# A change to a kernel

A Trainium2 kernel in Tile. Each change is traced through the code before it is run; then its result is given, and at the end why.

## The inputs

From the reference program:

~~~python
D_MODEL = 1024
BATCH = 1
SEQ = 256
DEPTH = 2
CHUNK = 64
MEM_LEN = 256
QBLOCK = 128
EPS = 1e-6
DIFF_HEADS = 4
DIFF_DK = 64
DIFF_DV = 2 * DIFF_DK
DIFF_SCALE = DIFF_DK ** -0.5
MLA_HEADS = 4
MLA_NOPE = 128
MLA_ROPE = 64
MLA_DV = 128
MLA_Q_LORA = 256
MLA_KV_LORA = 128
MLA_SCALE = (MLA_NOPE + MLA_ROPE) ** -0.5
ROPE_BASE = 10000.0
EVEN_SPLITS = (DIFF_HEADS * 2 * DIFF_DK, DIFF_HEADS * 2 * DIFF_DK, DIFF_HEADS * DIFF_DV, MLA_Q_LORA, MLA_KV_LORA, MLA_ROPE)
EVEN_IN = sum(EVEN_SPLITS)
EVEN_MIX = DIFF_HEADS * DIFF_DV + MLA_HEADS * MLA_DV
SB_HEADS = 16
SB_DH = 64
SB_WIDTH = SB_HEADS * SB_DH
SB_SCALE = SB_DH ** -0.5
XA_HEADS = 4
XA_DH = D_MODEL // XA_HEADS
D_FF = 4 * D_MODEL
N_EVEN = (DEPTH + 1) // 2
N_ODD = DEPTH // 2
kernel_name = 'chunk_causal_hybrid_diff_mla_stickbreak'
_drawn_inputs = setup_inputs
def setup_inputs(seed: int = 0) -> dict:
    key = jax.random.key(seed)
    ks = iter(jax.random.split(key, 40))
    def nrm(shape, scale):
        return jax.random.normal(next(ks), shape, jnp.float32) * scale
    def gain(shape):
        return 1.0 + nrm(shape, 0.02)
    L, E, O, D = DEPTH, N_EVEN, N_ODD, D_MODEL
    return {
        'x': nrm((BATCH, SEQ, D), 1.0),
        'mem': nrm((BATCH, MEM_LEN, D), 1.0),
        'ev_norm': gain((E, D)),
        'ev_w_in': nrm((E, D, EVEN_IN), D ** -0.5),
        'diff_lq1': nrm((E, DIFF_DK), 0.1),
        'diff_lk1': nrm((E, DIFF_DK), 0.1),
        'diff_lq2': nrm((E, DIFF_DK), 0.1),
        'diff_lk2': nrm((E, DIFF_DK), 0.1),
        'diff_subln': gain((E, DIFF_DV)),
        'mla_g_cq': gain((E, MLA_Q_LORA)),
        'mla_w_uq': nrm((E, MLA_Q_LORA, MLA_HEADS * (MLA_NOPE + MLA_ROPE)), MLA_Q_LORA ** -0.5),
        'mla_g_ckv': gain((E, MLA_KV_LORA)),
        'mla_w_ukv': nrm((E, MLA_KV_LORA, MLA_HEADS * (MLA_NOPE + MLA_DV)), MLA_KV_LORA ** -0.5),
        'ev_w_out': nrm((E, EVEN_MIX, D), EVEN_MIX ** -0.5),
        'od_norm': gain((O, D)),
        'sb_w_in': nrm((O, D, 3 * SB_WIDTH), D ** -0.5),
        'sb_w_out': nrm((O, SB_WIDTH, D), SB_WIDTH ** -0.5),
        'xa_norm': gain((L, D)),
        'xa_mem_norm': gain((L, D)),
        'xa_wq': nrm((L, D, D), D ** -0.5),
        'xa_wkv': nrm((L, D, 2 * D), D ** -0.5),
        'xa_wo': nrm((L, D, D), D ** -0.5),
        'mlp_norm': gain((L, D)),
        'mlp_w1': nrm((L, D, D_FF), D ** -0.5),
        'mlp_w2': nrm((L, D_FF, D), D_FF ** -0.5),
        'final_norm': gain((D,)),
    }
def setup_inputs(seed=0):
    import zlib
    import numpy as np
    out = dict(_drawn_inputs(seed))
    spreads = {}
    factors = {'ev_norm': 2.723,
     'diff_lk1': 3.028,
     'diff_lq2': 3.193,
     'diff_subln': 4.658,
     'mla_g_cq': 8.0,
     'mla_g_ckv': 8.0,
     'od_norm': 6.231,
     'xa_norm': 8.0,
     'xa_mem_norm': 8.0,
     'final_norm': 2.793}
    for name, (base, spread) in spreads.items():
        noise = np.random.default_rng([zlib.crc32(name.encode()), seed]).standard_normal(out[name].shape)
        drawn = base * np.exp(spread * noise) if base else spread * noise
        out[name] = __import__('jax').numpy.asarray(drawn.astype(out[name].dtype))
    for name, factor in factors.items():
        out[name] = (out[name] * factor).astype(out[name].dtype)
    return out
~~~

## The kernel

This version passes the check below. Parts that the changes do not touch are left out, as marked.

~~~python
from contextlib import ExitStack
import numpy as np
import concourse.bass as bass
import concourse.tile as tile
from concourse import mybir
from concourse._compat import with_exitstack
F32 = mybir.dt.float32
F32R = mybir.dt.float32r
AF = mybir.ActivationFunctionType
ALU = mybir.AluOpType
AX = mybir.AxisListType
P = 128
T = 256
D = 1024
KT = D // P
EPS = 1e-6
NEG = -1.0e30
LAMBDA_INIT = 0.8 - 0.6
MLA_SCALE = 192.0 ** -0.5
C_ID, C_PERM, C_ONE = 0, 128, 256
C_COS, C_SIN = 384, 640
C_ALIBI = 896
C_MLA = 1920
C_SB = 2176
C_SCAN = 2304
C_END = 3072
G_EV, G_XA, G_MLP, G_OD, G_FIN, G_MEM = 0, (8, 32), (16, 40), 24, 48, (56, 64)
G_SUB, G_CQ, G_CKV = 72, 73, 75
G_END = 76
class Norm:
    def __init__(self, kb, gain, split=True):
        self.kb, self.gain = kb, gain
        if split:
            self.hi = kb.act.tile([P, KT, T], F32R, name="act_hi", tag="act")
            self.lo = kb.act.tile([P, KT, T], F32R, name="act_lo", tag="act")
        self.acc = kb.k1.tile([P, T], F32, name="acc", tag="k1")
        self.first = True
        self.split = split
    def part(self, src, kt):
        kb = self.kb
        nc = kb.nc
        g = kb.gains[:, self.gain + kt:self.gain + kt + 1]
        if self.split:
            nc.scalar.activation(out=self.hi[:, kt, :], in_=src, func=AF.Copy, scale=g)
            nc.vector.scalar_tensor_tensor(out=self.lo[:, kt, :], in0=src, scalar=g,
                                           in1=self.hi[:, kt, :].bitcast(F32),
                                           op0=ALU.mult, op1=ALU.subtract)
        if self.first:
            nc.scalar.activation(out=self.acc, in_=src, func=AF.Square)
            self.first = False
        else:
            sq = kb.k1.tile([P, T], F32, name="sq", tag="k1")
            nc.scalar.activation(out=sq, in_=src, func=AF.Square)
            nc.gpsimd.tensor_tensor(out=self.acc, in0=self.acc, in1=sq, op=ALU.add)
    def finish(self, out=None):
        return self.kb.rsqrt_mean([self.acc], D, out=out)
class Builder:
    def __init__(self, ctx, tc, aps, out):
        self.tc, self.nc, self.aps, self.out = tc, tc.nc, aps, out
        pool = lambda name, bufs, **kw: ctx.enter_context(tc.tile_pool(name=name, bufs=bufs, **kw))
        self.const = pool("const", 1)
        self.raw = pool("raw", 5)
        self.whp = pool("whp", 5)
        self.wlp = pool("wlp", 5)
        self.act = pool("act", 9)
        self.k1 = pool("k1", 6)
        self.k2 = pool("k2", 10)
        self.k4 = pool("k4", 5)
        self.rt = pool("rt", 3)
        self.tiny = pool("tiny", 16)
        self.mm = pool("mm", 2, space=bass.MemoryType.PSUM)
        self.big = pool("big", 2, space=bass.MemoryType.PSUM)
        self.sm = pool("sm", 2, space=bass.MemoryType.PSUM)
    def t1(self, name):
        return self.k1.tile([P, T], F32, name=name, tag="k1")
    def t2(self, name, dt=F32):
        return self.k2.tile([P, 2, T], dt, name=name, tag="k2")
    def t4(self, name):
        return self.k4.tile([P, 4, T], F32, name=name, tag="k4")
    def tn(self, name):
        return self.tiny.tile([P, 8], F32, name=name, tag="tiny")
    def ps_mm(self):
        return self.mm.tile([P, 2, T], F32, name="ps_mm", tag="mm")
    def ps_sm(self):
        return self.sm.tile([P, 2, T], F32, name="ps_sm", tag="sm")
    def ps_big(self):
        return self.big.tile([P, 2, 512], F32, name="ps_big", tag="big")
    def unit(self, name, i, width=1024):
        nc = self.nc
        raw = self.raw.tile([P, 1024], F32, name="raw", tag="raw")[:, :width]
        wh = self.whp.tile([P, 1024], F32R, name="wh", tag="wh")[:, :width]
        wl = self.wlp.tile([P, 1024], F32R, name="wl", tag="wl")[:, :width]
        nc.sync.dma_start(out=raw, in_=self.aps[name][i])
        nc.scalar.copy(out=wh, in_=raw)
        nc.vector.tensor_tensor(out=wl, in0=raw, in1=wh.bitcast(F32), op=ALU.subtract)
        return wh, wl
    def passes(self, out, pairs, start=True, stop=True, **kw):
        n = len(pairs)
        for i, ((lh, ll), (rh, rl)) in enumerate(pairs):
            mm = self.nc.tensor.matmul
            mm(out, lhsT=lh, rhs=rh, start=start and i == 0, stop=False, **kw)
            mm(out, lhsT=lh, rhs=rl, start=False, stop=False, **kw)
            mm(out, lhsT=ll, rhs=rh, start=False, stop=stop and i == n - 1, **kw)
    def split_into(self, hi, lo, src):
        self.nc.scalar.copy(out=hi, in_=src)
        self.nc.vector.tensor_tensor(out=lo, in0=src, in1=hi.bitcast(F32), op=ALU.subtract)
    def rsqrt_mean(self, accs, n, out=None, w=T):
        nc = self.nc
        full = w == T
        ps = self.sm.tile([P, 512], F32, name="ps_sum", tag="sm")
        k = len(accs)
        for i, a in enumerate(accs):
            nc.tensor.matmul(ps[:, 0:w], lhsT=self.ones, rhs=a, start=i == 0, stop=i == k - 1)
        if full:
            for tt in range(2):
                for i, a in enumerate(accs):
                    nc.tensor.matmul(ps[:, w + tt:w + tt + 1], lhsT=a[:, tt * P:(tt + 1) * P],
                                     rhs=self.ones[:, 0:1], start=i == 0, stop=i == k - 1)
            w += 2
        if out is not None:
            r = out
        elif full:
            r = self.rt.tile([P, 258], F32, name="r", tag="rt")
        else:
            r = self.k2.tile([P, 512], F32, name="r", tag="k2")
        ms = self.k2.tile([P, 512], F32, name="ms", tag="k2")[:, :w]
        y = self.k2.tile([P, 512], F32, name="y", tag="k2")[:, :w]
        nc.vector.tensor_scalar(out=ms, in0=ps[:, 0:w], scalar1=1.0 / n, scalar2=EPS,
                                op0=ALU.mult, op1=ALU.add)
        nc.scalar.activation(out=y, in_=ms, func=AF.Ln)
        nc.scalar.activation(out=y, in_=y, func=AF.Exp, scale=-0.5)
        nc.vector.tensor_tensor(out=ms, in0=ms, in1=y, op=ALU.mult)
        nc.vector.tensor_tensor(out=ms, in0=ms, in1=y, op=ALU.mult)
        nc.vector.tensor_scalar(out=ms, in0=ms, scalar1=-0.5, scalar2=1.5, op0=ALU.mult, op1=ALU.add)
        nc.vector.tensor_tensor(out=r[:, 0:w], in0=y, in1=ms, op=ALU.mult)
        return r
    def bc2(self, r):
        return r[:, None, 0:T].broadcast_to([P, 2, T])
    def proj_t(self, units, n, ps, i):
        wh, wl = units
        self.passes(ps[:, i, :], [((wh[:, kt * P:(kt + 1) * P], wl[:, kt * P:(kt + 1) * P]),
                                   (n.hi[:, kt, :], n.lo[:, kt, :])) for kt in range(KT)])
    def proj_pair(self, name, i, n):
        ps = self.ps_mm()
        for k in range(2):
            self.proj_t(self.unit(name, i + k), n, ps, k)
        return ps
    def proj_nat(self, name, i, n):
        ps = self.ps_mm()
        halves = [self.unit(name, i), self.unit(name, i + 1)]
        for tt in range(2):
            pairs = []
            for kt in range(KT):
                wh, wl = halves[kt // 4]
                s = slice((kt % 4) * T, (kt % 4 + 1) * T)
                ts = slice(tt * P, (tt + 1) * P)
                pairs.append(((n.hi[:, kt, ts], n.lo[:, kt, ts]), (wh[:, s], wl[:, s])))
            self.passes(ps[:, tt, :], pairs)
        return ps
    def evac_nat(self, dst, ps, r):
        for tt in range(2):
            self.nc.scalar.activation(out=dst[:, tt, :], in_=ps[:, tt, :], func=AF.Copy,
                                      scale=r[:, T + tt:T + tt + 1])
    def out_proj(self, name, o, nxt):
        for nt in range(KT):
            u = self.unit(name, nt)
            ps = self.ps_mm()
            self.proj_t(u, o, ps, 0)
            h = self.hT[:, nt, :]
            self.nc.vector.tensor_tensor(out=h, in0=ps[:, 0, :], in1=h, op=ALU.add)
            nxt.part(h, nt)
    def mem_start(self, l):
        raws = []
        for i in range(2):
            m = self.raw.tile([P, 1024], F32, name="raw", tag="raw")
            self.nc.sync.dma_start(out=m, in_=self.aps["memT"][i])
            raws.append(m)
        if l == 0:
            self.mem_norm = [Norm(self, G_MEM[0]), None]
        else:
            self.mem_norm[1] = Norm(self, G_MEM[1]) if False else self.split_only(G_MEM[1])
        n = self.mem_norm[l]
        for kt in range(KT):
            src = raws[kt // 4][:, (kt % 4) * T:(kt % 4 + 1) * T]
            if l == 0:
                n.part(src, kt)
            else:
                self.split_part(n, src, kt)
        if l == 0:
            self.rm = self.const.tile([P, 258], F32, name="rm")
            n.finish(out=self.rm)
        self.kT[l] = self.act.tile([P, KT, T], F32, name="kT", tag="act")
        self.vN[l] = self.act.tile([P, 2, D], F32, name="vN", tag="act")
        self.kv_todo[l] = list(range(8))
    def split_only(self, gain):
        n = Norm.__new__(Norm)
        n.kb, n.gain = self, gain
        n.hi = self.act.tile([P, KT, T], F32R, name="act_hi", tag="act")
        n.lo = self.act.tile([P, KT, T], F32R, name="act_lo", tag="act")
        return n
    def split_part(self, n, src, kt):
        g = self.gains[:, n.gain + kt:n.gain + kt + 1]
        self.nc.scalar.activation(out=n.hi[:, kt, :], in_=src, func=AF.Copy, scale=g)
        self.nc.vector.scalar_tensor_tensor(out=n.lo[:, kt, :], in0=src, scalar=g,
                                            in1=n.hi[:, kt, :].bitcast(F32),
                                            op0=ALU.mult, op1=ALU.subtract)
    def fill(self, l, count):
        nc = self.nc
        for _ in range(count):
            if not self.kv_todo[l]:
                return
            i = self.kv_todo[l].pop(0)
            n = self.mem_norm[l]
            if i < 4:
                ps = self.proj_pair("xkv%d" % l, 2 * i, n)
                nc.vector.tensor_tensor(out=self.kT[l][:, 2 * i:2 * i + 2, :], in0=ps,
                                        in1=self.bc2(self.rm), op=ALU.mult)
            else:
                ps = self.proj_nat("xkv%d" % l, 2 * i, n)
                c = (i - 4) * T
                self.evac_nat(self.vN[l][:, :, c:c + T], ps, self.rm)
    def transposes(self, p2):
        nc = self.nc
        ps = self.ps_big()
        for hh in range(2):
            for b in range(3):
                nc.tensor.transpose(out=ps[:, hh, b * P:(b + 1) * P],
                                    in_=p2[:, hh, b * P:(b + 1) * P], identity=self.ident)
        pT = self.k4.tile([P, 2, 384], F32, name="pT", tag="k4")
        nc.scalar.copy(out=pT, in_=ps[:, :, 0:384])
        return pT
    def pv(self, out, pT, v0, v1):
        nc = self.nc
        nc.tensor.matmul(out, lhsT=v0, rhs=pT[:, 0:T], start=True, stop=False)
        nc.tensor.matmul(out[:, P:T], lhsT=v1, rhs=pT[:, T:384], start=False, stop=True)
    def softmax_rows(self, ps, tabs, scale, normalise):
        nc = self.nc
        lg = self.k4.tile([P, 2, 384], F32, name="lg", tag="k4")
        mx, nm, sums, inv = self.tn("mx"), self.tn("nm"), self.tn("sums"), self.tn("inv")
# ... lines 240 to 262 left out
    def scores(self, ps, hh, parts):
        n = len(parts)
        for tt, (a, b, s) in enumerate(((0, 128, 128), (128, 384, 256))):
            for i, (q, k) in enumerate(parts):
                self.nc.tensor.matmul(ps[:, hh, a:b], lhsT=q[:, tt * P:(tt + 1) * P], rhs=k[:, 0:s],
                                      start=i == 0, stop=i == n - 1)
    def rope(self, dst, x, w):
        nc = self.nc
        ps = self.ps_sm()
        nc.tensor.matmul(ps[:, 0:w, :], lhsT=self.perm, rhs=x[:, 0:w, :], start=True, stop=True)
        z = self.t2("rope_z")
        cos = self.cos[:, None, :].broadcast_to([P, w, T])
        sin = self.sin[:, None, :].broadcast_to([P, w, T])
        nc.vector.tensor_tensor(out=z[:, 0:w, :], in0=ps[:, 0:w, :], in1=sin, op=ALU.mult)
        nc.vector.tensor_tensor(out=x[:, 0:w, :], in0=x[:, 0:w, :], in1=cos, op=ALU.mult)
        for rows in dst:
            rs = slice(*rows[0])
            nc.vector.tensor_tensor(out=rows[1], in0=x[rs, 0:w, :], in1=z[rs, 0:w, :], op=ALU.add)
    def mixer0(self, n, nxt):
        nc = self.nc
        ps_cq = self.proj_pair("w_in0", 0, n)
        ps_kv = self.proj_pair("w_in0", 2, n)
        r = n.finish()
        cq = self.t2("cq")
        nc.vector.tensor_tensor(out=cq, in0=ps_cq, in1=self.bc2(r), op=ALU.mult)
        ckr = self.t2("ckr")
        nc.vector.tensor_tensor(out=ckr, in0=ps_kv, in1=self.bc2(r), op=ALU.mult)
        def latent(x, w, gain):
            hi, lo = self.t2("lat_hi", F32R), self.t2("lat_lo", F32R)
            sq = self.t2("lat_sq")
            nc.scalar.activation(out=sq[:, 0:w, :], in_=x[:, 0:w, :], func=AF.Square)
            for i in range(w):
                g = self.gains[:, gain + i:gain + i + 1]
                nc.scalar.activation(out=hi[:, i, :], in_=x[:, i, :], func=AF.Copy, scale=g)
                nc.vector.scalar_tensor_tensor(out=lo[:, i, :], in0=x[:, i, :], scalar=g,
                                               in1=hi[:, i, :].bitcast(F32),
                                               op0=ALU.mult, op1=ALU.subtract)
            return hi, lo, self.rsqrt_mean([sq[:, i, :] for i in range(w)], P * w)
        ch, cl, r_ckv = latent(ckr, 1, G_CKV)
        qh, ql, r_cq = latent(cq, 2, G_CQ)
        uh, ul = self.unit("w_ukv", 0)
        kn = self.t4("kn")
        for pr in range(2):
            ps = self.ps_mm()
            for i in range(2):
                s = slice((2 * pr + i) * P, (2 * pr + i + 1) * P)
                self.passes(ps[:, i, :], [((uh[:, s], ul[:, s]), (ch[:, 0, :], cl[:, 0, :]))])
            nc.vector.tensor_tensor(out=kn[:, 2 * pr:2 * pr + 2, :], in0=ps, in1=self.bc2(r_ckv),
                                    op=ALU.mult)
        vb = self.k4.tile([P, 2, 512], F32, name="vb", tag="k4")
        for tt in range(2):
            ps = self.mm.tile([P, 512], F32, name="ps_vb", tag="mm")
            ts = slice(tt * P, (tt + 1) * P)
            self.passes(ps, [((ch[:, 0, ts], cl[:, 0, ts]), (uh[:, 512:1024], ul[:, 512:1024]))])
            nc.scalar.activation(out=vb[:, tt, :], in_=ps, func=AF.Copy,
                                 scale=r_ckv[:, T + tt:T + tt + 1])
        uh, ul = self.unit("w_uqn", 0)
        qn = self.t4("qn")
        for pr in range(2):
            ps = self.ps_mm()
            for i in range(2):
                pairs = []
                for k in range(2):
                    s = slice(k * 512 + (2 * pr + i) * P, k * 512 + (2 * pr + i + 1) * P)
                    pairs.append(((uh[:, s], ul[:, s]), (qh[:, k, :], ql[:, k, :])))
                self.passes(ps[:, i, :], pairs)
            nc.vector.tensor_tensor(out=qn[:, 2 * pr:2 * pr + 2, :], in0=ps, in1=self.bc2(r_cq),
                                    op=ALU.mult)
        uh, ul = self.unit("w_uqr", 0, 512)
        ps = self.ps_mm()
        for i in range(2):
            pairs = []
            for k in range(2):
                s = slice(k * 256 + i * P, k * 256 + (i + 1) * P)
                pairs.append(((uh[:, s], ul[:, s]), (qh[:, k, :], ql[:, k, :])))
            self.passes(ps[:, i, :], pairs)
        qx = self.t2("qx")
        nc.vector.tensor_tensor(out=qx, in0=ps, in1=self.bc2(r_cq), op=ALU.mult)
        qr = self.t4("qr")
        nc.gpsimd.memset(qr, 0.0)
        self.rope([((0, 64), qr[0:64, 0::2, :]), ((64, 128), qr[64:128, 1::2, :])], qx, 2)
        kr = self.t1("kr")
        self.rope([((0, 128), kr[:, None, :])], ckr[:, 1:2, :], 1)
        oh = self.act.tile([P, KT, T], F32R, name="act_hi", tag="act")
        ol = self.act.tile([P, KT, T], F32R, name="act_lo", tag="act")
        def mla_pair(pr):
            ps = self.ps_big()
            for hh in range(2):
                h = 2 * pr + hh
                self.scores(ps, hh, [(qn[:, h, :], kn[:, h, :]), (qr[:, h, :], kr)])
            p2, _ = self.softmax_rows(ps, (self.mla_mask, self.mla_mask), MLA_SCALE, True)
            pT = self.transposes(p2)
            po = self.ps_sm()
            for hh in range(2):
                c = slice((2 * pr + hh) * P, (2 * pr + hh + 1) * P)
                self.pv(po[:, hh, :], pT[:, hh, :], vb[:, 0, c], vb[:, 1, c])
            k = 4 + 2 * pr
            self.split_into(oh[:, k:k + 2, :], ol[:, k:k + 2, :], po)
        def diff_proj(pr):
            ps = self.proj_nat("w_in0", 4 + 6 * pr, n)
            av = self.t2("av")
            self.evac_nat(av, ps, r)
            ps = self.proj_pair("w_in0", 6 + 6 * pr, n)
            q = self.t2("dq")
            nc.vector.scalar_tensor_tensor(out=q, in0=ps, scalar=0.125, in1=self.bc2(r),
                                           op0=ALU.mult, op1=ALU.mult)
            ps = self.proj_pair("w_in0", 8 + 6 * pr, n)
            k = self.t2("dk")
            nc.vector.tensor_tensor(out=k, in0=ps, in1=self.bc2(r), op=ALU.mult)
            return q, k, av
        def diff_pair(pr, q, k, av):
            pd = self.k4.tile([P, 2, 384], F32, name="pd", tag="k4")
            for hd in range(2):
                h = 2 * pr + hd
                ps = self.ps_big()
                for half in range(2):
                    rs = slice(64 * half, 64 * half + 64)
                    self.scores(ps, half, [(q[rs, hd, :], k[rs, hd, :])])
                tab = self.alibi[:, h * T:(h + 1) * T]
                e, inv = self.softmax_rows(ps, (tab, tab), 1.0, False)
                c2 = self.tn("c2")
                nc.vector.tensor_scalar(out=c2[:, 0:2], in0=inv[:, 2:4], scalar1=self.neglam,
                                        scalar2=None, op0=ALU.mult)
                for tt, (a, b) in enumerate(((0, 128), (128, 384))):
                    nc.vector.tensor_scalar(out=e[:, 1, a:b], in0=e[:, 1, a:b],
                                            scalar1=c2[:, tt:tt + 1], scalar2=None, op0=ALU.mult)
                    nc.vector.scalar_tensor_tensor(out=pd[:, hd, a:b], in0=e[:, 0, a:b],
                                                   scalar=inv[:, tt:tt + 1], in1=e[:, 1, a:b],
                                                   op0=ALU.mult, op1=ALU.add)
            pT = self.transposes(pd)
            po = self.ps_sm()
            for hd in range(2):
                c = slice(hd * P, (hd + 1) * P)
                self.pv(po[:, hd, :], pT[:, hd, :], av[:, 0, c], av[:, 1, c])
            o = self.t2("do")
            nc.scalar.copy(out=o, in_=po)
            sq = self.t2("dsq")
            nc.scalar.activation(out=sq, in_=po, func=AF.Square)
            rs = self.rsqrt_mean([sq.rearrange("p a b -> p (a b)")], P, w=512)
            nc.vector.scalar_tensor_tensor(out=o, in0=o, scalar=self.gsub,
                                           in1=rs.rearrange("p (a b) -> p a b", a=2),
                                           op0=ALU.mult, op1=ALU.mult)
            self.split_into(oh[:, 2 * pr:2 * pr + 2, :], ol[:, 2 * pr:2 * pr + 2, :], o)
        d0 = diff_proj(0)
        mla_pair(0)
        mla_pair(1)
        diff_pair(0, *d0)
        d1 = diff_proj(1)
        diff_pair(1, *d1)
        self.fill(0, 8)
        o = Norm.__new__(Norm)
        o.hi, o.lo = oh, ol
        self.out_proj("w_out0", o, nxt)
    def mixer1(self, n, nxt):
        nc = self.nc
        o = Norm.__new__(Norm)
        o.hi = self.act.tile([P, KT, T], F32R, name="act_hi", tag="act")
        o.lo = self.act.tile([P, KT, T], F32R, name="act_lo", tag="act")
        r = None
        for g in range(4):
            ps = self.proj_pair("w_in1", 6 * g, n)
            if r is None:
                r = n.finish()
            q = self.t2("sq_q")
            nc.vector.tensor_tensor(out=q, in0=ps, in1=self.bc2(r), op=ALU.mult)
            ps = self.proj_pair("w_in1", 6 * g + 2, n)
            k = self.t2("sq_k")
            nc.vector.tensor_tensor(out=k, in0=ps, in1=self.bc2(r), op=ALU.mult)
            ps = self.proj_nat("w_in1", 6 * g + 4, n)
            v = self.t2("sq_v")
            self.evac_nat(v, ps, r)
            for pp in range(2):
                ps = self.ps_big()
                for tt, (a, b, s) in enumerate(((0, 128, 128), (128, 384, 256))):
                    for hh in range(2):
                        rs = slice(64 * hh, 64 * hh + 64)
                        nc.tensor.matmul(ps[:, hh, a:b], lhsT=q[rs, pp, tt * P:(tt + 1) * P],
                                         rhs=k[rs, pp, 0:s], start=True, stop=True)
                diag = ps[:, :, 0:384].rearrange("p h (b c) -> p h b c", b=3)[:, :, 0::2, :]
                nc.vector.tensor_tensor(out=diag, in0=diag, op=ALU.add,
                                        in1=self.sb_mask[:, None, None, :].broadcast_to([P, 2, 2, P]))
                beta = self.k4.tile([P, 2, 384], F32, name="beta", tag="k4")
                keep = self.k4.tile([P, 2, 384], F32, name="keep", tag="k4")
                nc.scalar.activation(out=keep, in_=ps[:, :, 0:384], func=AF.Sigmoid, scale=-0.125)
                nc.scalar.activation(out=beta, in_=ps[:, :, 0:384], func=AF.Sigmoid, scale=0.125)
                c = self.k4.tile([P, 2, 384], F32, name="sfx", tag="k4")
                nc.vector.tensor_tensor_scan(out=c.rearrange("p a b -> p (a b)")[:, ::-1],
                                             data0=keep.rearrange("p a b -> p (a b)")[:, ::-1],
                                             data1=self.scan1, initial=1.0, op0=ALU.mult, op1=ALU.add)
                for a, b in ((0, 127), (128, 383)):
                    nc.vector.tensor_tensor(out=beta[:, :, a:b], in0=beta[:, :, a:b],
                                            in1=c[:, :, a + 1:b + 1], op=ALU.mult)
                    nc.gpsimd.memset(beta[:, :, b:b + 1], 0.0)
                pT = self.transposes(beta)
                po = self.sm.tile([P, T], F32, name="ps_o", tag="sm")
                for blk, (a, b, t0) in enumerate(((0, 256, 0), (256, 384, 128))):
                    for hh in range(2):
                        rs = slice(64 * hh, 64 * hh + 64)
                        cs = slice((2 * pp + hh) * 64, (2 * pp + hh) * 64 + 64)
                        nc.tensor.matmul(po[rs, t0:T], lhsT=v[:, blk, cs], rhs=pT[:, hh, a:b],
                                         start=blk == 0, stop=blk == 1)
                kt = 2 * g + pp
                self.split_into(o.hi[:, kt, :], o.lo[:, kt, :], po)
        self.fill(1, 8)
        self.out_proj("w_out1", o, nxt)
    def cross(self, l, n, nxt):
        nc = self.nc
        o = Norm.__new__(Norm)
        o.hi = self.act.tile([P, KT, T], F32R, name="act_hi", tag="act")
        o.lo = self.act.tile([P, KT, T], F32R, name="act_lo", tag="act")
        kT, vN = self.kT[l], self.vN[l]
        sc = self.tn("sc")
        first = True
        for pr in range(2):
            ps = self.ps_big().rearrange("p a (b c) -> p a b c", b=2)
            for hh in range(2):
                h = 2 * pr + hh
                pq = self.proj_pair("wq%d" % l, 2 * h, n)
                q = self.t2("xq")
                nc.scalar.copy(out=q, in_=pq)
                for tt in range(2):
                    for i in range(2):
                        nc.tensor.matmul(ps[:, hh, tt, :], lhsT=q[:, i, tt * P:(tt + 1) * P],
                                         rhs=kT[:, 2 * h + i, :], start=i == 0, stop=i == 1)
            if first:
                r = n.finish()
                nc.vector.tensor_scalar(out=sc[:, 0:2], in0=r[:, T:T + 2], scalar1=1.0 / 16.0,
                                        scalar2=None, op0=ALU.mult)
                first = False
            nm, sums, inv = self.tn("nm"), self.tn("sums"), self.tn("inv")
            nc.vector.tensor_reduce(out=nm[:, 0:4].rearrange("p (a b) -> p a b", a=2), in_=ps,
                                    axis=AX.X, op=ALU.max, negate=True)
            nc.vector.tensor_tensor(out=nm[:, 0:4].rearrange("p (a b) -> p a b", a=2),
                                    in0=nm[:, 0:4].rearrange("p (a b) -> p a b", a=2),
                                    in1=sc[:, None, 0:2].broadcast_to([P, 2, 2]), op=ALU.mult)
            e = self.k4.tile([P, 2, 2, T], F32, name="xe", tag="k4")
            for hh in range(2):
                for tt in range(2):
                    c = 2 * hh + tt
                    nc.scalar.activation(out=e[:, hh, tt, :], in_=ps[:, hh, tt, :], func=AF.Exp,
                                         bias=nm[:, c:c + 1], scale=sc[:, tt:tt + 1],
                                         accum_out=sums[:, c:c + 1])
# ... lines 505 to 517 left out
            pT = self.k4.tile([P, 2, 2, T], F32, name="xpT", tag="k4")
# ... lines 519 to 530 left out
    def mlp(self, l, n, nxt):
        nc = self.nc
        accs = None
        fs = []
        TAIL = 4
        def w2_part(j, u, nts):
            wh, wl = u
            fh, fl = fs[j // 2]
            i = j % 2
            for nt in nts:
                s = slice(nt * P, (nt + 1) * P)
                out = accs[nt // 4][:, nt % 4, :]
                self.passes(out, [((wh[:, s], wl[:, s]), (fh[:, i, :], fl[:, i, :]))],
                            start=j == 0 and nt % 2 == 0, stop=j == 31, skip_group_check=True)
        r2 = None
        tail = []
        for j in range(17):
            if j < 16:
                ps = self.proj_pair("w1_%d" % l, 2 * j, n)
                m = self.t2("m")
                nc.scalar.activation(out=m, in_=ps, func=AF.Relu)
                fh, fl = self.t2("fh", F32R), self.t2("fl", F32R)
                nc.scalar.activation(out=fh, in_=m, func=AF.Square)
                nc.vector.tensor_tensor(out=m, in0=m, in1=m, op=ALU.mult)
                nc.vector.tensor_tensor(out=fl, in0=m, in1=fh.bitcast(F32), op=ALU.subtract)
                fs.append((fh, fl))
            if j == 0:
                r = n.finish()
                r2 = self.rt.tile([P, 258], F32, name="r", tag="rt")
                nc.vector.tensor_tensor(out=r2[:, 0:T], in0=r[:, 0:T], in1=r[:, 0:T], op=ALU.mult)
                continue
            if accs is None:
                accs = [self.big.tile([P, 4, T], F32, name="ps_acc", tag="big") for _ in range(2)]
            for k in (2 * j - 2, 2 * j - 1):
                u = self.unit("w2_%d" % l, k)
                if k < 32 - TAIL:
                    w2_part(k, u, range(8))
                else:
                    tail.append((k, u))
        for pr in range(4):
            for k, u in tail:
                w2_part(k, u, (2 * pr, 2 * pr + 1))
            t = self.t2("dh")
            nc.vector.tensor_tensor(out=t, in0=accs[pr // 2][:, 2 * (pr % 2):2 * (pr % 2) + 2, :],
                                    in1=self.bc2(r2), op=ALU.mult)
            h = self.hT[:, 2 * pr:2 * pr + 2, :]
            nc.vector.tensor_tensor(out=h, in0=h, in1=t, op=ALU.add)
            for i in range(2):
                nxt.part(self.hT[:, 2 * pr + i, :], 2 * pr + i)
    def build(self):
        nc = self.nc
        self.kT, self.vN, self.kv_todo = {}, {}, {}
        self.hT = self.const.tile([P, KT, T], F32, name="hT")
        self.gains = self.const.tile([P, G_END], F32, name="gains")
        nc.sync.dma_start(out=self.gains, in_=self.aps["gains"])
        for i in range(4):
            nc.sync.dma_start(out=self.hT[:, 2 * i:2 * i + 2, :], in_=self.aps["xT"][i])
        n = Norm(self, G_EV)
        for kt in range(KT):
            n.part(self.hT[:, kt, :], kt)
        cst = self.const.tile([P, C_END], F32, name="cst")
        nc.gpsimd.dma_start(out=cst, in_=self.aps["cst"])
        col = lambda a, w: cst[:, a:a + w]
        self.ident, self.perm, self.ones = col(C_ID, P), col(C_PERM, P), col(C_ONE, P)
        self.cos, self.sin = col(C_COS, T), col(C_SIN, T)
        self.alibi, self.mla_mask = col(C_ALIBI, 4 * T), col(C_MLA, T)
        self.sb_mask, self.scan1 = col(C_SB, P), col(C_SCAN, 768)
        lqk = self.const.tile([P, 4, 64], F32, name="lqk")
        nc.gpsimd.dma_start(out=lqk, in_=self.aps["lam"])
        lam = self.const.tile([P, 4], F32, name="lam")
        prod = self.t1("prod")[:, 0:P].rearrange("p (a b) -> p a b", a=2)
        nc.vector.tensor_tensor(out=prod, in0=lqk[:, 0::2, :], in1=lqk[:, 1::2, :], op=ALU.mult)
        nc.vector.tensor_reduce(out=lam[:, 0:2], in_=prod, axis=AX.X, op=ALU.add)
        nc.scalar.activation(out=lam[:, 0:2], in_=lam[:, 0:2], func=AF.Exp)
        nc.vector.tensor_tensor(out=lam[:, 2:3], in0=lam[:, 0:1], in1=lam[:, 1:2], op=ALU.subtract)
        nc.vector.tensor_scalar(out=lam[:, 2:3], in0=lam[:, 2:3], scalar1=LAMBDA_INIT, scalar2=-1.0,
                                op0=ALU.add, op1=ALU.mult)
        self.neglam = lam[:, 2:3]
        gsub = self.const.tile([P, 1], F32, name="gsub")
        nc.vector.tensor_scalar(out=gsub, in0=self.gains[:, G_SUB:G_SUB + 1],
                                scalar1=1.0 - LAMBDA_INIT, scalar2=None, op0=ALU.mult)
        self.gsub = gsub
        self.mem_start(0)
        xa = Norm(self, G_XA[0])
        self.mixer0(n, xa)
        ml = Norm(self, G_MLP[0])
        self.cross(0, xa, ml)
        od = Norm(self, G_OD)
        self.mlp(0, ml, od)
        self.mem_start(1)
        xa = Norm(self, G_XA[1])
        self.mixer1(od, xa)
        ml = Norm(self, G_MLP[1])
        self.cross(1, xa, ml)
        fin = Norm(self, G_FIN, split=False)
        self.mlp(1, ml, fin)
        r = fin.finish()
        ov = self.out.rearrange("(k p) t -> p k t", p=P)
        for kt in range(KT):
            y = self.t1("y_out")
            nc.vector.scalar_tensor_tensor(out=y, in0=self.hT[:, kt, :],
                                           scalar=self.gains[:, G_FIN + kt:G_FIN + kt + 1],
                                           in1=r[:, 0:T], op0=ALU.mult, op1=ALU.mult)
            nc.sync.dma_start(out=ov[:, kt, :], in_=y)
@with_exitstack
def trunk_kernel(ctx: ExitStack, tc: tile.TileContext, aps, out):
    Builder(ctx, tc, aps, out).build()
def _kt_by_cols(w, cols):
    k, n = w.shape
    a = w.reshape(k // P, P, n // cols, cols).transpose(2, 1, 0, 3)
    return np.ascontiguousarray(a).reshape(n // cols, P, (k // P) * cols)
def _t_units(w):
    return _kt_by_cols(w, P)
def _nat_units(w):
    n = w.shape[1]
    a = w.reshape(2, 4, P, n // T, T).transpose(3, 0, 2, 1, 4)
    return np.ascontiguousarray(a).reshape(n // T * 2, P, 1024)
def _row_units(w):
    return np.ascontiguousarray(w).reshape(w.shape[0] // P, P, w.shape[1])
# ... lines 650 to 692 left out
    aq, ak, av = w[:, 0:512], w[:, 512:1024], w[:, 1024:1536]
    cq, ckv, kr = w[:, 1536:1792], w[:, 1792:1920], w[:, 1920:1984]
    parts = [_t_units(cq), _t_units(ckv), _t_units(np.concatenate([kr, kr], 1))]
    for pr in range(2):
# ... lines 697 to 721 left out
def kernel(**inputs):
# ... lines 723 to 727 left out
    for name, a in host.items():
        arrays["in_" + name] = a
        aps[name] = nc.dram_tensor("in_" + name, a.shape, mybir.dt.from_np(a.dtype),
                                   kind="ExternalInput").ap()
    out = nc.dram_tensor("out_T", (D, T), F32, kind="ExternalOutput").ap()
# ... lines 733 to 737 left out
~~~

## The check

Each version is built for the chip and then run in the instruction-level simulator with its race detector on. The run must end, and the outputs must be finite and agree with the reference within bounds. A version can fail by a data race, a semaphore race, a deadlock, NaN or inf, wrong values, a read of memory that it has not written, or a refusal by the build. The simulator fills memory that was never written with NaN and refuses most reads of bytes that still belong to an earlier tile. Tile gives a tile its slot at its first write; tiles of one tag take their slots in the order in which the code first writes them, while other ready work may be reordered; a deadlock over slots is found when the kernel is built.

## Change 1, to the kernel above

~~~diff
--- before.py
+++ after.py
@@ -27,43 +27,59 @@
 G_EV, G_XA, G_MLP, G_OD, G_FIN, G_MEM = 0, (8, 32), (16, 40), 24, 48, (56, 64)
 G_SUB, G_CQ, G_CKV = 72, 73, 75
 G_END = 76
-class Norm:
-    def __init__(self, kb, gain, split=True):
-        self.kb, self.gain = kb, gain
-        if split:
-            self.hi = kb.act.tile([P, KT, T], F32R, name="act_hi", tag="act")
-            self.lo = kb.act.tile([P, KT, T], F32R, name="act_lo", tag="act")
-        self.acc = kb.k1.tile([P, T], F32, name="acc", tag="k1")
-        self.first = True
-        self.split = split
+class Split:
+    def __init__(self, kb):
+        self.hi = kb.act.tile([P, KT, T], F32R, name="act_hi", tag="act")
+        self.lo = kb.act.tile([P, KT, T], F32R, name="act_lo", tag="act")
+class Norm(Split):
+    def __init__(self, kb, gain, sums=True):
+        super().__init__(kb)
+        self.kb, self.gain, self.sums, self.acc = kb, gain, sums, None
     def part(self, src, kt):
+        nc = self.kb.nc
+        g = self.kb.gains[:, self.gain + kt:self.gain + kt + 1]
+        nc.scalar.activation(out=self.hi[:, kt, :], in_=src, func=AF.Copy, scale=g)
+        nc.vector.scalar_tensor_tensor(out=self.lo[:, kt, :], in0=src, scalar=g,
+                                       in1=self.hi[:, kt, :].bitcast(F32),
+                                       op0=ALU.mult, op1=ALU.subtract)
+        if self.sums:
+            self.square(src)
+    def square(self, src):
         kb = self.kb
         nc = kb.nc
-        g = kb.gains[:, self.gain + kt:self.gain + kt + 1]
-        if self.split:
-            nc.scalar.activation(out=self.hi[:, kt, :], in_=src, func=AF.Copy, scale=g)
-            nc.vector.scalar_tensor_tensor(out=self.lo[:, kt, :], in0=src, scalar=g,
-                                           in1=self.hi[:, kt, :].bitcast(F32),
-                                           op0=ALU.mult, op1=ALU.subtract)
-        if self.first:
-            nc.scalar.activation(out=self.acc, in_=src, func=AF.Square)
-            self.first = False
+        sq = kb.t1("sq")
+        nc.scalar.activation(out=sq, in_=src, func=AF.Square)
+        if self.acc is None:
+            self.acc = sq
         else:
-            sq = kb.k1.tile([P, T], F32, name="sq", tag="k1")
-            nc.scalar.activation(out=sq, in_=src, func=AF.Square)
             nc.gpsimd.tensor_tensor(out=self.acc, in0=self.acc, in1=sq, op=ALU.add)
     def finish(self, out=None):
         return self.kb.rsqrt_mean([self.acc], D, out=out)
+class Final:
+    def __init__(self, kb):
+        self.kb = kb
+        self.y = kb.act.tile([P, KT, T], F32, name="y", tag="act")
+        self.sqs = []
+    def part(self, src, kt):
+        nc = self.kb.nc
+        sq = self.kb.t1("sqf")
+        nc.scalar.activation(out=sq, in_=src, func=AF.Square)
+        if kt == 0:
+            self.ps = self.kb.sm.tile([P, 512], F32, name="ps_sum", tag="sm")
+        nc.tensor.matmul(self.ps[:, 0:T], lhsT=self.kb.ones, rhs=sq, start=kt == 0, stop=kt == KT - 1)
+        nc.gpsimd.tensor_scalar(out=self.y[:, kt, :], in0=src,
+                                scalar1=self.kb.gains[:, G_FIN + kt:G_FIN + kt + 1], scalar2=0.0,
+                                op0=ALU.mult, op1=ALU.add)
 class Builder:
     def __init__(self, ctx, tc, aps, out):
         self.tc, self.nc, self.aps, self.out = tc, tc.nc, aps, out
         pool = lambda name, bufs, **kw: ctx.enter_context(tc.tile_pool(name=name, bufs=bufs, **kw))
         self.const = pool("const", 1)
-        self.raw = pool("raw", 5)
-        self.whp = pool("whp", 5)
-        self.wlp = pool("wlp", 5)
-        self.act = pool("act", 9)
-        self.k1 = pool("k1", 6)
+        self.raw = pool("raw", 4)
+        self.whp = pool("whp", 4)
+        self.wlp = pool("wlp", 4)
+        self.act = pool("act", 10)
+        self.k1 = pool("k1", 10)
         self.k2 = pool("k2", 10)
         self.k4 = pool("k4", 5)
         self.rt = pool("rt", 3)
@@ -116,11 +132,14 @@
                 for i, a in enumerate(accs):
                     nc.tensor.matmul(ps[:, w + tt:w + tt + 1], lhsT=a[:, tt * P:(tt + 1) * P],
                                      rhs=self.ones[:, 0:1], start=i == 0, stop=i == k - 1)
-            w += 2
+        return self.rsqrt_of(ps, n, w, full, out)
+    def rsqrt_of(self, ps, n, w, full, out=None, nat=True):
+        nc = self.nc
         if out is not None:
-            r = out
+            r, w = out, T + 2
         elif full:
             r = self.rt.tile([P, 258], F32, name="r", tag="rt")
+            w = T + 2 if nat else T
         else:
             r = self.k2.tile([P, 512], F32, name="r", tag="k2")
         ms = self.k2.tile([P, 512], F32, name="ms", tag="k2")[:, :w]
@@ -175,35 +194,15 @@
             m = self.raw.tile([P, 1024], F32, name="raw", tag="raw")
             self.nc.sync.dma_start(out=m, in_=self.aps["memT"][i])
             raws.append(m)
-        if l == 0:
-            self.mem_norm = [Norm(self, G_MEM[0]), None]
-        else:
-            self.mem_norm[1] = Norm(self, G_MEM[1]) if False else self.split_only(G_MEM[1])
-        n = self.mem_norm[l]
+        n = self.mem_norm[l] = Norm(self, G_MEM[l], sums=l == 0)
         for kt in range(KT):
-            src = raws[kt // 4][:, (kt % 4) * T:(kt % 4 + 1) * T]
-            if l == 0:
-                n.part(src, kt)
-            else:
-                self.split_part(n, src, kt)
+            n.part(raws[kt // 4][:, (kt % 4) * T:(kt % 4 + 1) * T], kt)
         if l == 0:
             self.rm = self.const.tile([P, 258], F32, name="rm")
             n.finish(out=self.rm)
         self.kT[l] = self.act.tile([P, KT, T], F32, name="kT", tag="act")
         self.vN[l] = self.act.tile([P, 2, D], F32, name="vN", tag="act")
         self.kv_todo[l] = list(range(8))
-    def split_only(self, gain):
-        n = Norm.__new__(Norm)
-        n.kb, n.gain = self, gain
-        n.hi = self.act.tile([P, KT, T], F32R, name="act_hi", tag="act")
-        n.lo = self.act.tile([P, KT, T], F32R, name="act_lo", tag="act")
-        return n
-    def split_part(self, n, src, kt):
-        g = self.gains[:, n.gain + kt:n.gain + kt + 1]
-        self.nc.scalar.activation(out=n.hi[:, kt, :], in_=src, func=AF.Copy, scale=g)
-        self.nc.vector.scalar_tensor_tensor(out=n.lo[:, kt, :], in0=src, scalar=g,
-                                            in1=n.hi[:, kt, :].bitcast(F32),
-                                            op0=ALU.mult, op1=ALU.subtract)
     def fill(self, l, count):
         nc = self.nc
         for _ in range(count):
@@ -282,7 +281,7 @@
         nc = self.nc
         ps_cq = self.proj_pair("w_in0", 0, n)
         ps_kv = self.proj_pair("w_in0", 2, n)
-        r = n.finish()
+        r = self.rsqrt_mean(self.x_sq, D)
         cq = self.t2("cq")
         nc.vector.tensor_tensor(out=cq, in0=ps_cq, in1=self.bc2(r), op=ALU.mult)
         ckr = self.t2("ckr")
@@ -300,6 +299,19 @@
             return hi, lo, self.rsqrt_mean([sq[:, i, :] for i in range(w)], P * w)
         ch, cl, r_ckv = latent(ckr, 1, G_CKV)
         qh, ql, r_cq = latent(cq, 2, G_CQ)
+        def diff_proj(pr):
+            ps = self.proj_nat("w_in0", 4 + 6 * pr, n)
+            av = self.t2("av")
+            self.evac_nat(av, ps, r)
+            ps = self.proj_pair("w_in0", 6 + 6 * pr, n)
+            q = self.t2("dq")
+            nc.vector.scalar_tensor_tensor(out=q, in0=ps, scalar=0.125, in1=self.bc2(r),
+                                           op0=ALU.mult, op1=ALU.mult)
+            ps = self.proj_pair("w_in0", 8 + 6 * pr, n)
+            k = self.t2("dk")
+            nc.vector.tensor_tensor(out=k, in0=ps, in1=self.bc2(r), op=ALU.mult)
+            return q, k, av
+        d0 = diff_proj(0)
         uh, ul = self.unit("w_ukv", 0)
         kn = self.t4("kn")
         for pr in range(2):
@@ -343,8 +355,10 @@
         self.rope([((0, 64), qr[0:64, 0::2, :]), ((64, 128), qr[64:128, 1::2, :])], qx, 2)
         kr = self.t1("kr")
         self.rope([((0, 128), kr[:, None, :])], ckr[:, 1:2, :], 1)
-        oh = self.act.tile([P, KT, T], F32R, name="act_hi", tag="act")
-        ol = self.act.tile([P, KT, T], F32R, name="act_lo", tag="act")
+        d1 = diff_proj(1)
+        self.mem_start(0)
+        o_all = Split(self)
+        oh, ol = o_all.hi, o_all.lo
         def mla_pair(pr):
             ps = self.ps_big()
             for hh in range(2):
@@ -358,18 +372,6 @@
                 self.pv(po[:, hh, :], pT[:, hh, :], vb[:, 0, c], vb[:, 1, c])
             k = 4 + 2 * pr
             self.split_into(oh[:, k:k + 2, :], ol[:, k:k + 2, :], po)
-        def diff_proj(pr):
-            ps = self.proj_nat("w_in0", 4 + 6 * pr, n)
-            av = self.t2("av")
-            self.evac_nat(av, ps, r)
-            ps = self.proj_pair("w_in0", 6 + 6 * pr, n)
-            q = self.t2("dq")
-            nc.vector.scalar_tensor_tensor(out=q, in0=ps, scalar=0.125, in1=self.bc2(r),
-                                           op0=ALU.mult, op1=ALU.mult)
-            ps = self.proj_pair("w_in0", 8 + 6 * pr, n)
-            k = self.t2("dk")
-            nc.vector.tensor_tensor(out=k, in0=ps, in1=self.bc2(r), op=ALU.mult)
-            return q, k, av
         def diff_pair(pr, q, k, av):
             pd = self.k4.tile([P, 2, 384], F32, name="pd", tag="k4")
             for hd in range(2):
@@ -403,21 +405,15 @@
                                            in1=rs.rearrange("p (a b) -> p a b", a=2),
                                            op0=ALU.mult, op1=ALU.mult)
             self.split_into(oh[:, 2 * pr:2 * pr + 2, :], ol[:, 2 * pr:2 * pr + 2, :], o)
-        d0 = diff_proj(0)
+        diff_pair(0, *d0)
         mla_pair(0)
+        diff_pair(1, *d1)
         mla_pair(1)
-        diff_pair(0, *d0)
-        d1 = diff_proj(1)
-        diff_pair(1, *d1)
         self.fill(0, 8)
-        o = Norm.__new__(Norm)
-        o.hi, o.lo = oh, ol
-        self.out_proj("w_out0", o, nxt)
+        self.out_proj("w_out0", o_all, nxt)
     def mixer1(self, n, nxt):
         nc = self.nc
-        o = Norm.__new__(Norm)
-        o.hi = self.act.tile([P, KT, T], F32R, name="act_hi", tag="act")
-        o.lo = self.act.tile([P, KT, T], F32R, name="act_lo", tag="act")
+        o = Split(self)
         r = None
         for g in range(4):
             ps = self.proj_pair("w_in1", 6 * g, n)
@@ -467,9 +463,7 @@
         self.out_proj("w_out1", o, nxt)
     def cross(self, l, n, nxt):
         nc = self.nc
-        o = Norm.__new__(Norm)
-        o.hi = self.act.tile([P, KT, T], F32R, name="act_hi", tag="act")
-        o.lo = self.act.tile([P, KT, T], F32R, name="act_lo", tag="act")
+        o = Split(self)
         kT, vN = self.kT[l], self.vN[l]
         sc = self.tn("sc")
         first = True
@@ -489,6 +483,8 @@
                 nc.vector.tensor_scalar(out=sc[:, 0:2], in0=r[:, T:T + 2], scalar1=1.0 / 16.0,
                                         scalar2=None, op0=ALU.mult)
                 first = False
+            if l == 0:
+                self.fill(1, 2)
             nm, sums, inv = self.tn("nm"), self.tn("sums"), self.tn("inv")
             nc.vector.tensor_reduce(out=nm[:, 0:4].rearrange("p (a b) -> p a b", a=2), in_=ps,
                                     axis=AX.X, op=ALU.max, negate=True)
@@ -579,15 +575,21 @@
                 nxt.part(self.hT[:, 2 * pr + i, :], 2 * pr + i)
     def build(self):
         nc = self.nc
-        self.kT, self.vN, self.kv_todo = {}, {}, {}
+        self.kT, self.vN, self.kv_todo, self.mem_norm = {}, {}, {}, {}
         self.hT = self.const.tile([P, KT, T], F32, name="hT")
         self.gains = self.const.tile([P, G_END], F32, name="gains")
+        nc.scalar.preload_act_table_set("natural_log_exp_and_others")
         nc.sync.dma_start(out=self.gains, in_=self.aps["gains"])
         for i in range(4):
             nc.sync.dma_start(out=self.hT[:, 2 * i:2 * i + 2, :], in_=self.aps["xT"][i])
-        n = Norm(self, G_EV)
+        n = Norm(self, G_EV, sums=False)
         for kt in range(KT):
             n.part(self.hT[:, kt, :], kt)
+        self.x_sq = []
+        for kt in range(KT):
+            sq = self.t1("sq")
+            nc.scalar.activation(out=sq, in_=self.hT[:, kt, :], func=AF.Square)
+            self.x_sq.append(sq)
         cst = self.const.tile([P, C_END], F32, name="cst")
         nc.gpsimd.dma_start(out=cst, in_=self.aps["cst"])
         col = lambda a, w: cst[:, a:a + w]
@@ -610,28 +612,27 @@
         nc.vector.tensor_scalar(out=gsub, in0=self.gains[:, G_SUB:G_SUB + 1],
                                 scalar1=1.0 - LAMBDA_INIT, scalar2=None, op0=ALU.mult)
         self.gsub = gsub
-        self.mem_start(0)
         xa = Norm(self, G_XA[0])
         self.mixer0(n, xa)
+        self.mem_start(1)
         ml = Norm(self, G_MLP[0])
         self.cross(0, xa, ml)
         od = Norm(self, G_OD)
         self.mlp(0, ml, od)
-        self.mem_start(1)
         xa = Norm(self, G_XA[1])
         self.mixer1(od, xa)
         ml = Norm(self, G_MLP[1])
         self.cross(1, xa, ml)
-        fin = Norm(self, G_FIN, split=False)
+        fin = Final(self)
         self.mlp(1, ml, fin)
-        r = fin.finish()
+        r = self.rsqrt_of(fin.ps, D, T, True, nat=False)
         ov = self.out.rearrange("(k p) t -> p k t", p=P)
-        for kt in range(KT):
-            y = self.t1("y_out")
-            nc.vector.scalar_tensor_tensor(out=y, in0=self.hT[:, kt, :],
-                                           scalar=self.gains[:, G_FIN + kt:G_FIN + kt + 1],
-                                           in1=r[:, 0:T], op0=ALU.mult, op1=ALU.mult)
-            nc.sync.dma_start(out=ov[:, kt, :], in_=y)
+        rb = r[:, None, 0:T].broadcast_to([P, 2, T])
+        for i, (eng, dma) in enumerate(((nc.vector, nc.sync), (nc.vector, nc.scalar),
+                                        (nc.vector, nc.sync), (nc.gpsimd, nc.gpsimd))):
+            y = fin.y[:, 2 * i:2 * i + 2, :]
+            eng.tensor_tensor(out=y, in0=y, in1=rb, op=ALU.mult)
+            dma.dma_start(out=ov[:, 2 * i:2 * i + 2, :], in_=y)
 @with_exitstack
 def trunk_kernel(ctx: ExitStack, tc: tile.TileContext, aps, out):
     Builder(ctx, tc, aps, out).build()
~~~

### Trace

1. The diff in order.
 - `Norm` splits into `Split` (act `hi`/`lo`) and `Norm`, with `acc` created lazily as the first `sq` (k1). `Final` is new: `y` in act, `sqf` in k1, `ps_sum` in sm.
 - Pools: raw, whp and wlp go 5→4, act 9→10, k1 6→10. k2 (10), k4 (5) and rt (3) are unchanged.
 - `rsqrt_mean` hands its second half to `rsqrt_of`, which chooses `w`.
 - `mem_start` uses `Norm(..., sums=l == 0)`; `split_only` and `split_part` are removed.
 - `mixer0`: `r` comes from `self.x_sq`. `diff_proj(0)` moves before `w_ukv`. `diff_proj(1)` moves before the heads, and `mem_start(0)` moves from `build` to just before them. The head order becomes diff 0, mla 0, diff 1, mla 1.
 - `mixer1` and `cross` use `Split`; `cross(0)` adds `fill(1, 2)`.
 - `build`: `mem_norm = {}`, a table preload, eight `x_sq` tiles (k1), `mem_start(1)` earlier, and a new output tail.

2. Space. A raw, wh or wl slot is 4 KiB per partition, so three fewer gives −12 KiB. One act slot is 8·256·4 = 8 KiB, and four k1 slots of 1 KiB add 4 KiB. The net change is 0 bytes.

3. Does `rsqrt_of` pick the right width?
 - Full, no `out`: `w = T + 2 = 258`, matching columns 256 and 257 written by the per-token matmuls.
 - `out=self.rm`: 258 as well.
 - `w=512`: `full` is False and `w` stays 512.
 - Final: `nat=False` gives 256, and `ps[:, 0:T]` is all that its matmuls write.
 No unwritten column is read.

4. k1. `x_sq` holds eight tiles until the first `rsqrt_mean` of `mixer0`; `prod` is the ninth. The limit is 10. Later users are `acc` plus transient `sq` tiles, `kr` and `Final`'s `sqf` tiles. In `square`, the first trip sets `acc = sq`, and trips 1 to 7 add into it. That fits.

5. act, in first-write order: n (2), mem0 (2), oh/ol (2), kT0, vN0, xa (2). That makes ten, with n dead after `diff_proj(1)`. In `cross(0)`: xa 2, kT0, vN0, mem1 2, kT1 and o 2 make 9; ml is written in `out_proj`, when xa and kT0 no longer have readers ahead. In `mixer1`: od 2, mem1 2, kT1, o 2, vN1 make 8, plus xa 2 makes 10. Slots come from a free pool, so these counts suffice.

6. wh/wl at four slots. `mlp` keeps `tail` units 28 to 31, exactly four. Units 28 and 29 are taken at j=15, after the two `w1` units of that trip, whose readers are already traced; 30 and 31 come at j=16, which has no `w1`. They are then consumed by `w2_part` with no further `unit` call. It fits exactly.

7. k2, with d0 and d1 held longer. At `latent(cq)`: cq, ckr, ch, cl, qh, ql, lat_sq, ms, y = 9. After d0: ckr, ch, cl, qh, ql plus av, q, k = 8. At the q rope, ch and cl are gone: ckr, qh, ql, three of d0, qx, rope_z is at most 8. With d1: 6, plus ms and y in `mem_start(0)` = 8. At the end of `diff_pair(0)`: d1's three plus do, dsq, r, ms, y = 8. Ten slots hold throughout. For rt, r, r_ckv and r_cq make three of three.

8. k4 still has five slots of 4 KiB, and the head order changed around it. Which tiles are live when `diff_pair(0)` starts?
 - `kn = self.t4("kn")`, `vb = self.k4.tile(...)`, `qn = self.t4("qn")` and `qr = self.t4("qr")` are all tag "k4" and all written before the heads.
 - Their last readers are `mla_pair(1)`: scores read `qn[:, h, :]`, `kn[:, h, :]`, `qr[:, h, :]`, and `pv` reads `vb`. `mla_pair(1)` is now last. So four slots stay taken until then.

9. Is one remaining slot enough for `mla_pair`? `softmax_rows` takes `lg`. `pT` is first written by `nc.scalar.copy(out=pT, in_=ps...)`, after the transposes have read `p2`. So `lg` can be released before `pT` needs a slot, and four plus one works. This explains why five slots suffice with the old order.

10. Is one slot enough for `diff_pair(0)`? First trip, hd=0:
 - `e, inv = self.softmax_rows(ps, (tab, tab), 1.0, False)` first-writes `lg`, tag "k4": the fifth slot. Part of `softmax_rows` is left out. However, `e` is indexed `[:, 1, a:b]` up to 384, so it holds 768 floats, 3 KiB, which a 2 KiB k2 slot cannot hold. `lg` is the `[P, 2, 384]` tile declared there.
 - `pd` is first written by `scalar_tensor_tensor(out=pd[:, hd, a:b], in0=e[:, 0, a:b], ..., in1=e[:, 1, a:b])`. That instruction reads `e`, so `e` cannot be released before `pd` has its slot.
 - Demand at that point: kn, vb, qn, qr, e, pd = 6 slots against 5.

11. Could some holder be freed by reordered work? The tiles kn, qn, qr and vb need `mla_pair(0)` and `mla_pair(1)` to finish. Each of those needs its own `lg` and `pT` from tag "k4", and these are first written after `pd` in code order. Their score tiles from the two-slot `big` pool also queue behind `diff_pair(0)`'s `ps_big` for `transposes(pd)`, which needs `pd`. So `pd` waits for a slot, the slots wait for mla, and mla waits behind `pd`. In the old order diff ran after `mla_pair(1)`, when those four slots were free, leaving room for pd, e and pT. The cycle is closed on every schedule.

12. Remaining places, briefly. In `Final`, the GpSimd `tensor_scalar` reads `hT` and gains in SBUF and writes SBUF, so the Trainium skill's ban on GpSimd with PSUM is not touched. The last `tensor_tensor` on GpSimd uses `fin.y` and `r`, both SBUF. `mem_start(1)` reads `rm` only through `fill`, and `rm` is written in `mem_start(0)`. `preload_act_table_set` is a new call whose acceptance the printed lines do not show; the Trainium skill does not say.

13. Weighing. Widths, k1, k2, act, rt and the weight slots all close. The k4 demand of six against five in `diff_pair(0)` is certain on every schedule and is met while the build assigns slots, before any value is computed. The only uncertainty is the unseen body of `softmax_rows`, and the size of `e` leaves little room for another reading. The forecast is a deadlock over slots found at build.

Verdict before the run: it deadlocks (chance of passing: 4 in 100).

### Result

The version deadlocked.

~~~text
DeadlockException: Deadlock detected!
Tile pd_906 (needed by I-930, InstTensorScalarPtr from kernel.py::391) is waiting for a slot of tag 'k4' of pool 'k4' (bufs=5); all of that tag's slots are held by kn_553, lg_912, qn_587, qr_637, vb_570.
Tile ps_mm_1290 (needed by I-1297, InstMatmult from kernel.py::117) is waiting for a slot of tag 'mm' of pool 'mm' (bufs=2); all of that tag's slots are held by ps_mm_1166, ps_mm_1228.
Tile wh_1416 (needed by I-1419, InstTensorCopy from kernel.py::110) is waiting for a slot of tag 'wh' (without tag= or offset=, a tile's tag is its name) of pool 'whp' (bufs=4); all of that tag's slots are held by wh_1292, wh_1322, wh_1354, wh_1384.
Tile raw_1541 (needed by I-1544, InstDMACopy from kernel.py::109) is waiting for a slot of tag 'raw' (without tag= or offset=, a tile's tag is its name) of pool 'raw' (bufs=4); all of that tag's slots are held by raw_1415, raw_1421, raw_1478, raw_1484.
If the tiles on a line above must be live at the same time, raise bufs= for their tag or give some of them another tag.
  line 734, in kernel: with tile.TileContext(nc) as tc:
~~~

## Trying a fix

Steps 10 and 11 found this fault. The message's first line ties pd_906 to tag 'k4' (bufs=5), held by kn_553, vb_570, qn_587, qr_637 and lg_912. A repair must house `pd` elsewhere; "act" has room and keeps the new head order.

~~~diff
--- before.py
+++ after.py
@@ -374,5 +374,5 @@
             self.split_into(oh[:, k:k + 2, :], ol[:, k:k + 2, :], po)
         def diff_pair(pr, q, k, av):
-            pd = self.k4.tile([P, 2, 384], F32, name="pd", tag="k4")
+            pd = self.act.tile([P, 2, 384], F32, name="pd", tag="act")
             for hd in range(2):
                 h = 2 * pr + hd
~~~

With `pd` gone, "k4" holds kn, vb, qn, qr and one of `lg` or `pT`: five of five. In "act", `n` is dead after `diff_proj(1)`, so mem0, `pd`, `oh` and `ol` make five of ten. A 3 KiB tile in an 8 KiB slot adds no space. The waits on mm, wh and raw likely queue behind `pd`. The remaining risk is a fault in code not yet simulated, such as the new output tail. Chance of passing: 85 in 100.

The patched version passed the check.

The run confirms that no deadlock over slots remains, the waits on mm, wh and raw included, and that the outputs agree; the patched version was not run on a chip. The patch cures the fault and keeps the new head order, but spends an "act" slot on each `pd`. The forecast's "one of `lg` or `pT`" leaned on the left-out body of `softmax_rows`. The sentence "A repair must house `pd` elsewhere" was too strict. The message also offers a larger `bufs=`, and running both mla pairs first would release the four tiles before `pd` is written, at the cost of the interleaved heads; neither was tried.

## Why change 1 failed

A tile takes its slot at its first write, and tiles of one tag are first written in code order; both come from the statement of the check. So a tag deadlocks where a first write finds every slot held by tiles whose last readers are the writing instruction itself or must wait for it. A last reader that merely comes later in the code, and does not wait for that write, may be reordered ahead of it. Before the change both mla pairs ran ahead of the diff pairs, so their four tiles had been released.

On a chip. The build stops while the instructions are being ordered, so no program exists and nothing reaches a chip.

The trace in hindsight. Steps 10 and 11 decided it, and both hold.

Step 10 leaned on the left-out body of `softmax_rows` for `e` being `lg`; the message supports that by listing `lg` among the holders. Step 9 leaned on the same body for `p2`, and the run, with four of the five slots still taken during the mla pairs, found no deadlock there.

Step 12 left the acceptance of `preload_act_table_set` open. The patched version keeps that call and passes, so the build takes it. The counts for k1, k2, rt and the four weight slots concern code that the patched version also keeps, and its run showed no second fault. The count for "act" in step 5 had room for `pd` as well.

To carry over. When a change moves a block ahead of the last readers of tiles sharing its tag, recount that tag at each first write in the moved block, adding any tile that the writing instruction itself reads, and compare with the tag's slots. A count above them is a deadlock where none of the holders' last readers can run before that write.
